# A change to a kernel

A Trainium2 kernel in Tile for eight cores. Each change is traced through the code before it is run; then its result is given, and at the end why.

## The inputs

From the reference program:

~~~python
D_MODEL = 1024
BATCH = 1
SEQ = 256
DEPTH = 1
DEC_BATCH = 1
DEC_SEQ = 1024
PAST_LEN = 128
N_META = 16
ATTN_WIDTH = D_MODEL // 2
POOL_WIDTH = D_MODEL // 2
MIX_WIDTH = ATTN_WIDTH + POOL_WIDTH
N_ATTN_HEADS = 4
ATTN_DV = ATTN_WIDTH // N_ATTN_HEADS
ATTN_DQK = ATTN_DV // 2
QK_COLS = N_ATTN_HEADS * 2 * ATTN_DQK
POOL_WINDOWS = (2, 4, 8, 16)
N_POOL_GROUPS = len(POOL_WINDOWS)
POOL_GROUP = POOL_WIDTH // N_POOL_GROUPS
IN_COLS = 2 * QK_COLS + ATTN_WIDTH + POOL_WIDTH
D_FF = 2816
N_BUCKETS = 32
MAX_DISTANCE = 128
Q_BLOCK = 128
EPS = 1e-6
kernel_name = "hymba_diffattn_pool_macaron_encoder"
_drawn_inputs = setup_float32
def setup_float32(seed: int = 0) -> dict:
    key = jax.random.key(0)
    ks = jax.random.split(key, 32)
    f32 = jnp.float32
    def nrm(k, shape, scale):
        return jax.random.normal(k, shape, f32) * scale
    def gain(k, shape):
        return 1.0 + 0.02 * jax.random.normal(k, shape, f32)
    return {
        "x_prompt": nrm(ks[0], (BATCH, SEQ, D_MODEL), 1.0),
        "x_sample": nrm(ks[1], (DEC_BATCH, DEC_SEQ, D_MODEL), 1.0),
        "meta_tokens": nrm(ks[2], (N_META, D_MODEL), 1.0),
        "rel_bias_table": nrm(ks[3], (N_BUCKETS, N_ATTN_HEADS), 0.5),
        "norm_ffn1": gain(ks[4], (DEPTH, D_MODEL)),
        "ffn1_w_gate": nrm(ks[5], (DEPTH, D_MODEL, D_FF), D_MODEL ** -0.5),
        "ffn1_w_up": nrm(ks[6], (DEPTH, D_MODEL, D_FF), D_MODEL ** -0.5),
        "ffn1_w_down": nrm(ks[7], (DEPTH, D_FF, D_MODEL), D_FF ** -0.5),
        "norm_mix": gain(ks[8], (DEPTH, D_MODEL)),
        "w_in": nrm(ks[9], (DEPTH, D_MODEL, IN_COLS), D_MODEL ** -0.5),
        "lambda_q1": nrm(ks[10], (DEPTH, ATTN_DQK), 0.1),
        "lambda_k1": nrm(ks[11], (DEPTH, ATTN_DQK), 0.1),
        "lambda_q2": nrm(ks[12], (DEPTH, ATTN_DQK), 0.1),
        "lambda_k2": nrm(ks[13], (DEPTH, ATTN_DQK), 0.1),
        "subln_gain": gain(ks[14], (DEPTH, ATTN_DV)),
        "pool_w": nrm(ks[15], (DEPTH, N_POOL_GROUPS, POOL_GROUP, POOL_GROUP), POOL_GROUP ** -0.5),
        "pool_scale": 1.0 + 0.1 * jax.random.normal(ks[16], (DEPTH, POOL_WIDTH), f32),
        "w_out": nrm(ks[17], (DEPTH, MIX_WIDTH, D_MODEL), MIX_WIDTH ** -0.5),
        "norm_ffn2": gain(ks[18], (DEPTH, D_MODEL)),
        "ffn2_w_gate": nrm(ks[19], (DEPTH, D_MODEL, D_FF), D_MODEL ** -0.5),
        "ffn2_w_up": nrm(ks[20], (DEPTH, D_MODEL, D_FF), D_MODEL ** -0.5),
        "ffn2_w_down": nrm(ks[21], (DEPTH, D_FF, D_MODEL), D_FF ** -0.5),
        "norm_final": gain(ks[22], (D_MODEL,)),
    }
def setup_float32(seed=0):
    import zlib
    import numpy as np
    out = dict(_drawn_inputs(seed))
    spreads = {}
    factors = {'norm_ffn1': 5.617,
     'norm_mix': 2.991,
     'lambda_q1': 200.0,
     'subln_gain': 119.135,
     'norm_ffn2': 25.93,
     'norm_final': 22.502,
     'lambda_q2': 64.0,
     'lambda_k2': 33.496,
     'pool_scale': 7.147}
    for name, (base, spread) in spreads.items():
        noise = np.random.default_rng([zlib.crc32(name.encode()), seed]).standard_normal(out[name].shape)
        drawn = base * np.exp(spread * noise) if base else spread * noise
        out[name] = __import__('jax').numpy.asarray(drawn.astype(out[name].dtype))
    for name, factor in factors.items():
        out[name] = (out[name] * factor).astype(out[name].dtype)
    return out
def setup_inputs():
    return {k: jnp.asarray(v).astype(jnp.bfloat16) for k, v in setup_float32(0).items()}
~~~

## The kernel

This version passes the check below. Parts that the changes do not touch are left out, as marked.

~~~python
import math
import numpy as np
import concourse.bass as bass
import concourse.tile as tile
from concourse import mybir
from concourse.replica_groups import get_hbm_peer
BF = mybir.dt.bfloat16
FH = mybir.dt.float16
F32 = mybir.dt.float32
AF = mybir.ActivationFunctionType
ALU = mybir.AluOpType
PSUM = bass.MemoryType.PSUM
CORES8 = ("core_a", "core_b", "hbm")
GROUPS = [list(range(8))]
EPS = 1e-6
LNEXP = "natural_log_exp_and_others"
SILU = "silu_and_others"
NR = 162
NQ = 160
NLINE = 2304
MSCALE = 2.0 ** -6
def input_shard_spec():
    return {
        "x_sample": (None, ("core_a", "core_b"), None),
        "x_prompt": (None, ("core_a", "core_b"), None),
        "meta_tokens": (("core_a", "core_b"), None),
        "ffn1_w_gate": (None, None, "hbm"),
        "ffn1_w_up": (None, None, "hbm"),
        "ffn1_w_down": (None, "hbm", None),
    }
def _bucket(rel):
    ret = np.where(rel > 0, 16, 0)
    n = np.abs(rel)
    nf = np.maximum(n, 1).astype(np.float32)
    large = 8 + (np.log(nf / np.float32(8)) / np.float32(math.log(16.0)) * np.float32(8)).astype(np.int32)
    large = np.minimum(large, 15)
    return ret + np.where(n < 8, n, large)
def _onehot():
    rel = np.arange(NLINE) - 1039
    b = _bucket(rel)
    return (b[None, :] == np.arange(32)[:, None]).astype(np.float32)
def _counts():
    out = np.zeros((8, 4, NQ), np.float32)
    for r in range(8):
        for g, w in enumerate((2, 4, 8, 16)):
            for base, n, length, lo in ((16 + 128 * r, 128, 1040, 0), (16 + 32 * r, 32, 272, 128)):
                pos = base + np.arange(n)
                c = np.clip(pos + w // 2, 0, length) - np.clip(pos - w // 2, 0, length)
                out[r, g, lo:lo + n] = 1.0 / c
    return out.reshape(8, 4 * NQ)
def kernel(tc, ins, outs):
    nc = tc.nc
    act, dve, pe, pool, sp = nc.scalar, nc.vector, nc.tensor, nc.gpsimd, nc.sync
    DOWN = 0.5 / MSCALE
    with tc.tile_pool(name="const", bufs=1) as cp, tc.tile_pool(name="gu", bufs=8) as gup, tc.tile_pool(
        name="dn", bufs=4
    ) as dnp, tc.tile_pool(name="work", bufs=1) as wk, tc.tile_pool(name="rot", bufs=2) as rot, tc.tile_pool(
        name="psO", bufs=2, space=PSUM
    ) as pO, tc.tile_pool(name="psS", bufs=2, space=PSUM) as pS, tc.tile_pool(name="psA", bufs=2, space=PSUM) as pA:
        def bank(pool_):
            return pool_.tile([128, 512], F32, name="bk", tag="t")
        def quads(pool_):
            return pool_.tile([128, 4, 128], F32, name="bk4", tag="t")
        def two():
            return pS.tile([128, 2, 512], F32, name="bk2", tag="t")
        ms_cm = tc.manual_schedule(engines={mybir.EngineType.PE, mybir.EngineType.DVE, mybir.EngineType.Activation, mybir.EngineType.Pool})
        ms_cm.__enter__()
        xs = wk.tile([128, 2, 1024], BF, name="xs", tag="hall")
        xp = wk.tile([68, 1024], BF, name="xp", tag="xp0")
        vecs = cp.tile([38, 128], BF, name="vecs")
# ... lines 71 to 76 left out
        def load_w(nm, c, n=256):
            t = gup.tile([128, 8, 256], BF, name="w", tag="w")
            ld = sp.dma_start(out=t[:, :, 0:n], in_=ins[nm][0].rearrange("(k p) f -> p k f", p=128)[:, :, c * 256:c * 256 + n])
            return t, ld
        def load_gu(pref, c, n=256):
            return [load_w(pref + nm, c, n) for nm in ("_w_gate", "_w_up")]
        def load_dn2(c):
            t = dnp.tile([128, 22, 256], BF, name="wd", tag="wd")
            ld = sp.dma_start(out=t[:], in_=ins["ffn2_w_down"][0].rearrange("(f p) d -> p f d", p=128)[:, :, c * 256:(c + 1) * 256])
            return t, ld
        gu1 = [load_gu("ffn1", c) for c in range(4)]
        idb = cp.tile([128, 128], BF, name="idb")
# ... lines 89 to 93 left out
        idr = cp.tile([128, 128], FH, name="idr")
        pool.memset(idr[:], 1.0)
        pool.affine_select(out=idr[:], in_=idr[:], pattern=[[1, 128]], compare_op=ALU.is_equal, fill=0.0, base=-127, channel_multiplier=1)
        ones = cp.tile([128, 128], BF, name="ones")
        dve.memset(ones[:], 1.0)
        onef = cp.tile([1, 1], F32, name="onef")
        dve.memset(onef[:], 1.0)
        epsc = cp.tile([128, 1], F32, name="epsc")
# ... lines 102 to 105 left out
        tab = cp.tile([32, 4], BF, name="tab")
        pool.dma_start(out=tab[:], in_=ins["rel_bias_table"][:, :])
        oh = wk.tile([32, 1472], BF, name="oh", tag="recv")
        pool.dma_start(out=oh[:, 0:1168], in_=oneh[:, bass.ds(pid * (-128) + 896, 1168)])
        pool.dma_start(out=oh[:, 1168:1472], in_=oneh[:, bass.ds(pid * (-32) + 992, 304)])
        vec2 = cp.tile([30, 128], BF, name="vec2")
# ... lines 112 to 116 left out
        lamv = cp.tile([128, 4, 64], BF, name="lamv")
        for i, nm in enumerate(("lambda_q1", "lambda_k1", "lambda_q2", "lambda_k2")):
            pool.dma_start(out=lamv[:, i, :], in_=ins[nm][:, :].to_broadcast([128, 64]))
        rc = cp.tile([128, 4, NQ], F32, name="rc")
        pool.dma_start(out=rc[:].rearrange("p g t -> p (g t)"), in_=cnts[bass.ds(pid, 1), :].to_broadcast([128, 4 * NQ]))
        pw = cp.tile([128, 4, 128], BF, name="pw")
        pool.dma_start(out=pw[:], in_=ins["pool_w"][0].rearrange("g c d -> c g d"))
        psc = cp.tile([128, 512], BF, name="psc")
        pool.dma_start(out=psc[:], in_=ins["pool_scale"][:, :].to_broadcast([128, 512]))
        pws = cp.tile([128, 4, 128], FH, name="pws")
        gv = cp.tile([128, 38], F32, name="gv")
        gs8 = cp.tile([128, 1], F32, name="gs8")
        def rms_scale(pss, n, name, scaled=True):
            lg = wk.tile([128, n], F32, name="lg" + name, tag="rm")
            act.activation(lg[:], pss, AF.Ln, bias=epsc[:], scale=1.0 / 1024)
            rs = wk.tile([128, n], F32, name="rs" + name, tag="rs")
            ex = act.activation(rs[:], lg[:], AF.Exp, scale=-0.5)
            if not scaled:
                return rs, None, ex
            rm = wk.tile([128, n], F32, name="rm" + name, tag="rm")
            dve.tensor_scalar(out=rm[:], in0=rs[:], scalar1=MSCALE, scalar2=None, op0=ALU.mult)
            return rs, rm, ex
        def ffn_up(src, n, chunks, stats, emit_m, fp, ko=range(8)):
# ... lines 140 to 142 left out
            for (wg, wu), cols in chunks:
                for j in range(cols // 128):
# ... lines 145 to 150 left out
                    t1 = fp.tile([128, n], F32, name="t1")
                    t2 = fp.tile([128, n], F32, name="t2")
                    sg = fp.tile([128, n], F32, name="sg")
# ... lines 154 to 161 left out
        xT = wk.tile([128, 8, 2, NR], BF, name="xT", tag="big0")
        xg = wk.tile([128, 8, N2], FH, name="xg", tag="big1")
        sqx = wk.tile([128, 8, N2], BF, name="sqx", tag="h1")
        m = wk.tile([128, 11, 2, NR], FH, name="m", tag="m")
# ... lines 166 to 171 left out
        f1_cm = tc.tile_pool(name="f1", bufs=2)
        f1 = f1_cm.__enter__()
        if True:
# ... lines 175 to 187 left out
            def stats1():
                pt, k0, k1 = pts.pop()
                act.activation(xT[:, k0:k1], pt[:, 0:k1 - k0], AF.Copy)
                pss = bank(pA)[:, 0:N2]
                for k in range(8):
                    pe.matmul(pss, lhsT=ones[:], rhs=sqx[:, k, :], start=k == 0, stop=k == 7)
                rs, rm, ex = rms_scale(pss, N2, "1")
                act.preload_act_table_set(SILU)
                return rs, rm
            def side_vecs():
                pv2 = two()[:, 0, :].bitcast(BF)
                pe.transpose(pv2[:, 0:29], vec2[0:29, :], idb[0:29, 0:29])
                dve.tensor_copy(gv[:, 8:37], pv2[:, 0:29])
                dve.tensor_scalar(out=gs8[:], in0=gv[:, GS:GS + 1], scalar1=0.8, scalar2=None, op0=ALU.mult)
            lsb = wk.tile([4, 1472], BF, name="lsb", tag="hall")
            lineS = nc.dram_tensor("bias_line_s", [4, 1168], BF)
            lineP = nc.dram_tensor("bias_line_p", [4, 304], BF)
            def side_line():
                for i in range(0, 1472, 1024):
                    n = min(1024, 1472 - i)
                    pl = two()
                    for j in range(0, n, 512):
                        nn = min(512, n - j)
                        pe.matmul(pl[0:4, j // 512, 0:nn], lhsT=tab[:], rhs=oh[:, i + j:i + j + nn], start=True, stop=True)
                    dve.tensor_copy(lsb[:, i:i + n], pl[0:4].rearrange("p b j -> p (b j)")[:, 0:n])
                pool.dma_start(out=lineS[:, :], in_=lsb[:, 0:1168])
                pool.dma_start(out=lineP[:, :], in_=lsb[:, 1168:1472])
            Wr = cp.tile([128, 4, 1040], BF, name="Wr")
            Wpr = cp.tile([128, 272], BF, name="Wpr")
            coef = cp.tile([128, 2], F32, name="coef")
            epso = cp.tile([128, 1], F32, name="epso")
            def lambda_work():
                lp = cp.tile([128, 2, 64], F32, name="lp")
                lsum = cp.tile([128, 2], F32, name="lsum")
                lam = cp.tile([128, 3], F32, name="lam")
                dve.tensor_tensor(out=lp[:], in0=lamv[:, 0::2, :], in1=lamv[:, 1::2, :], op=ALU.mult)
                dve.tensor_reduce(out=lsum[:], in_=lp[:], axis=mybir.AxisListType.X, op=ALU.add)
                le = cp.tile([128, 2], F32, name="le")
# ... lines 226 to 232 left out
                dve.scalar_tensor_tensor(out=epso[:], in0=coef[:, 0:1], scalar=EPS, in1=coef[:, 0:1], op0=ALU.mult, op1=ALU.mult)
            dn1, dn2 = [], []
            win, wvp = {}, []
            def load_wvp(i):
                t = dnp.tile([128, 8, 512], BF, name="wvp", tag="wd")
                wvp.append(t)
                return sp.dma_start(out=t[:], in_=ins["w_in"][0].rearrange("(k p) f -> p k f", p=128)[:, :, i * 512:(i + 1) * 512])
            def chunks1():
                for c in range(6):
                    if c < 4:
                        yield gu1[c], 256
                    else:
                        yield gu1[c], 256 if c < 5 else 128
                    if c == 0:
                        for pt, k0, k1 in pts:
                            act.activation(xT[:, k0:k1], pt[:, 0:k1 - k0], AF.Copy)
                        for i in range(2):
                            t = dnp.tile([128, 11, 512], BF, name="wd1", tag="wd")
                            sp.dma_start(out=t[:], in_=ins["ffn1_w_down"][0].rearrange("(f p) d -> p f d", p=128)[:, :, i * 512:(i + 1) * 512])
                            dn1.append(t)
                        gu1.append(load_gu("ffn1", 4))
                    if c == 2:
                        side_vecs()
                    if c == 3:
                        side_line()
                    if c == 1:
                        gu1.append(load_gu("ffn1", 5, 128))
                    if c >= 2:
                        for i in {2: (2, 3), 3: (0, 1)}.get(c, ()):
# ... lines 262 to 264 left out
            def emit_m1(f, t2, sg):
                for i, off in ((0, par_d * NR), (1, NR - par_d * NR)):
                    dve.tensor_tensor(out=m[:, f, i, :], in0=t2[:, bass.ds(off, NR)], in1=sg[:, bass.ds(off, NR)], op=ALU.mult)
            ffn_up(xg, N2, chunks1(), stats1, emit_m1, f1)
        f1_cm.__exit__(None, None, None)
        h1 = wk.tile([128, 8, NR], F32, name="h1", tag="h1")
        ug = wk.tile([128, 8, NR], FH, name="ug", tag="ug")
        xch = wk.tile([128, 8, NR], F32, name="xch", tag="xch")
        recv = wk.tile([128, 8, NR], F32, name="recv", tag="recv")
        r2 = wk.tile([128, 8, NR], F32, name="r2", tag="h2")
        with tc.collective(replica_groups=GROUPS, shared_outs=[recv[:]], sems=4, alternate_barrier_sems=True) as cc:
            for d in range(8):
                ps = bank((pA, pO)[d % 2])[:, 0:NR]
                for f in range(11):
                    pe.matmul(ps, lhsT=dn1[d // 4][:, f, d % 4 * 128:d % 4 * 128 + 128], rhs=m[:, f, 1, :], start=f == 0, stop=f == 10)
                xc = act.activation(xch[:, d, :], ps, AF.Copy, scale=DOWN)
                if d == 3:
                    xcp = xc
# ... lines 283 to 293 left out
        for i in range(4):
            sl = slice(2 * i, 2 * i + 2)
            radds.append(pool.tensor_tensor(out=r2[:, sl, :], in0=recv[:, sl, :], in1=xT[:, sl, bass.ds(par_p, 1), :].squeeze(2), op=ALU.add))
        pss = bank(pA)[:, 0:NR]
        sq_prev = None
        for d in range(8):
            ps = bank(pO)[:, 0:NR]
            for f in range(11):
                pe.matmul(ps, lhsT=dn1[d // 4][:, f, d % 4 * 128:d % 4 * 128 + 128], rhs=m[:, f, 0, :], start=f == 0, stop=f == 10)
            dve.scalar_tensor_tensor(out=h1[:, d, :], in0=ps, scalar=DOWN, in1=r2[:, d, :], op0=ALU.mult, op1=ALU.add)
            dve.tensor_scalar(out=ug[:, d, :], in0=h1[:, d, :], scalar1=gv[:, G2 + d:G2 + d + 1], scalar2=None, op0=ALU.mult)
            sq = rot.tile([128, NR], BF, name="sqh")
            act.activation(sq[:], h1[:, d, :], AF.Square)
            if sq_prev is not None:
                pe.matmul(pss, lhsT=ones[:], rhs=sq_prev[:], start=d == 1, stop=False)
            sq_prev = sq
        def hold(ld, ins_):
            tc.add_manual_dep(ld.ins, ins_.ins.name, mybir.DependencyInfo(mybir.DependencyClass.Sync, mybir.DependencyReason.DATA), reason="prefetch behind the exchange")
        hold(sp.dma_start(out=Wr[:], in_=bass.AP(lineS, 0, [[1, 128], [1168, 4], [1, 1040]])), xcp)
        for b in range(4):
            hold(sp.dma_start(out=Wpr[32 * b:32 * b + 32, :], in_=bass.AP(lineP, (3 - b) * 304, [[1, 32], [1, 272]])), xcp)
        hold(load_wvp(3), xc)
        def load_wo(j):
            t = dnp.tile([128, 8, 512], BF, name="wo", tag="wd")
            wo.append(t)
            return sp.dma_start(out=t[:], in_=ins["w_out"][0].rearrange("(k p) f -> p k f", p=128)[:, :, j * 512:(j + 1) * 512])
        wo, gu2 = [], []
        def prefetch(c, after):
            gu2.append(load_gu("ffn2", c))
            for _, ld in gu2[c]:
                hold(ld, after)
        prefetch(0, xc)
        hold(load_wo(0), xc)
        kT = [wk.tile([128, 2, 128], FH, name=f"kT{i}") for i in range(2)]
        kpT = wk.tile([128, 4, 34], FH, name="kpT")
        qT = wk.tile([128, 4, NQ], FH, name="qT")
        vsp = wk.tile([128, 2, 512], FH, name="vsp", tag="xp0")
        vs, vp = vsp[:, 0, :], vsp[0:34, 1, :]
        pT = wk.tile([128, 4, NR], FH, name="pT")
        hsrc = wk.tile([128, 4, 34], FH, name="hsrc")
        kall = wk.tile([128, 2, 8, 2, 128], FH, name="kall", tag="big0")
        kpall = wk.tile([128, 8, 4, 34], FH, name="kpall", tag="m")
        vall = wk.tile([128, 8, 512], FH, name="vall", tag="big1")
        vpt = wk.tile([128, 2, 512], FH, name="vpt", tag="xp1")
        vma = wk.tile([16, 512], FH, name="vma")
        hall = wk.tile([128, 10, 4, 34], FH, name="hall", tag="hall")
        dve.memset(hall[:, 9], 0.0)
        cx_cm = tc.collective(replica_groups=GROUPS, shared_outs=[kall[:], kpall[:], vall[:], vpt[:], vma[:], hall[:, 1:9]], sems=8)
        cx = cx_cm.__enter__()
        def gather(i, dst, src, pat):
            cx.remote_dma_broadcast_einops(dst, src, remote_sem=cx.sems[i], repeat=pat)
            cx.wait_inc(cx.sems[i], 16, acquire=[dst])
        def proj(ps, i, n):
            for k in range(8):
                pe.matmul(ps, lhsT=win[i // 2][:, k, i % 2 * 128:i % 2 * 128 + 128], rhs=ug[:, k, 0:n], start=k == 0, stop=k == 7)
        kb = [two() for _ in range(2)]
        ph = [kb[h // 2][:, h % 2, 0:NR] for h in range(4)]
        for k in range(7):
            for h in range(4):
                pe.matmul(ph[h], lhsT=win[2 + h // 2][:, k, h % 2 * 128:h % 2 * 128 + 128], rhs=ug[:, k, :], start=k == 0, stop=False)
            if k == 3:
                pe.matmul(pss, lhsT=ones[:], rhs=sq_prev[:], start=False, stop=True)
        rs2, _, _ = rms_scale(pss, NR, "2", False)
        for h in range(4):
            pe.matmul(ph[h], lhsT=win[2 + h // 2][:, 7, h % 2 * 128:h % 2 * 128 + 128], rhs=ug[:, 7, :], start=False, stop=True)
        for i in range(2):
            dve.tensor_tensor(out=kpT[:, 2 * i:2 * i + 2, :], in0=kb[i][:, :, 128:NR], in1=rs2[:, 128:NR].unsqueeze(1).to_broadcast([128, 2, 34]), op=ALU.mult)
        gather(0, kpall[:], kpT[:], "R p h t -> S p R h t")
        for i in range(2):
            dve.tensor_tensor(out=kT[i][:], in0=kb[i][:, :, 0:128], in1=rs2[:, 0:128].unsqueeze(1).to_broadcast([128, 2, 128]), op=ALU.mult)
            gather(1 + i, kall[:, i], kT[i][:], "R p h t -> S p R h t")
        pc = bank(pA)
        rsc = wk.tile([128, 2], F32, name="rsc")
        for h in range(4):
            pk = bank(pO)
            proj(pk[:, 0:NQ], h, NQ)
            dve.scalar_tensor_tensor(out=qT[:, h, ::-1], in0=pk[:, 0:NQ], scalar=0.125, in1=rs2[:, 0:NQ], op0=ALU.mult, op1=ALU.mult)
            if h == 0:
                pe.matmul(pc[:, 0:1], lhsT=rs2[0:1, 0:128], rhs=onef[:], start=True, stop=True)
                pe.matmul(pc[0:34, 1:2], lhsT=rs2[0:1, 128:NR], rhs=onef[:], start=True, stop=True)
                rcp = dve.tensor_copy(rsc[:, 0:1], pc[:, 0:1])
                dve.tensor_copy(rsc[0:34, 1:2], pc[0:34, 1:2])
        hold(load_wo(1), rcp)
        def project_v(n, c0):
            pvv = bank(pA)
            for k in range(8):
                pe.matmul(pvv[0:n, :], lhsT=ug[:, k, c0:c0 + n], rhs=wvp[0][:, k, :], start=k == 0, stop=k == 7)
            return pvv
        def send_v(i, pvv):
            t, n = ((vs, 128), (vp, 34))[i]
            act.activation(t[0:n, :], pvv[0:n, :], AF.Copy, scale=rsc[0:n, i:i + 1])
            if i == 0:
                gather(6, vall[:], vs, "R p f -> S p R f")
                return
            for j in range(2):
                gather(3 + j, vpt[:, j, :], vp[16 * j:16 * j + 16, :], "R p f -> S (R p) f")
            gather(5, vma[:], vp[32:34, :], "R p f -> S (R p) f")
        mix = wk.tile([128, 8, NQ], FH, name="mix")
        pooled = wk.tile([128, 4, NQ], FH, name="pooled")
        h2 = wk.tile([128, 8, NQ], F32, name="h2", tag="h2")
        xg2 = wk.tile([128, 8, NQ], FH, name="xg2", tag="ug")
        sq2 = wk.tile([128, 8, NQ], BF, name="sq2", tag="xch2")
        gated = []
        with tc.tile_pool(name="att", bufs=2) as at:
            Lm = at.tile([128, 2, 4, 16], F32, name="Lm", bufs=1)
            mmin = at.tile([128, 2, 4], F32, name="mmin", bufs=1)
            class Item:
                def __init__(self, h):
                    self.h, self.P, self.S = h, [None, None], [None, None]
                    self.s = at.tile([128, 2], F32, name="s")
                def mm(self, cs=range(2)):
                    if self.h is None:
                        S = two()
                        self.S = [S, S]
                        for c in range(2):
                            r = slice(64 * c, 64 * c + 64)
                            for h in range(4):
                                b = 32 * (3 - h)
                                pe.matmul(S[b:b + 32, c, 16:272].rearrange("p (r j) -> p r j", r=8), lhsT=qT[r, h, 0:32], rhs=kpall[r, :, h, 0:32], start=True, stop=True, tile_position=(64 * c, b))
                                pe.matmul(S[b:b + 32, c, 0:16], lhsT=qT[r, h, 0:32], rhs=kpall[r, :, h, 32:34], start=True, stop=True, tile_position=(64 * c, b))
                        for h in range(4):
                            for c in range(2):
                                r = slice(64 * c, 64 * c + 64)
                                pe.matmul(S[:, c, 288 + 16 * h:304 + 16 * h], lhsT=qT[r, h, 32:160], rhs=kpall[r, :, h, 32:34], start=True, stop=True)
                        return
                    for c in cs:
                        r = slice(64 * c, 64 * c + 64)
                        self.S[c] = two()
                        for b in range(2):
                            pe.matmul(self.S[c][:, b, :].rearrange("p (r j) -> p r j", r=4), lhsT=qT[r, self.h, 32:160], rhs=kall[r, self.h // 2, 4 * b:4 * b + 4, self.h % 2, :], start=True, stop=True)
                def soft(self, c):
                    S, h = self.S[c], self.h
                    L = at.tile([128, 1040], F32, name="L")
                    mm = at.tile([128, 2], F32, name="mm")
                    self.P[c] = at.tile([128, 1040], FH, name=f"P{c}")
                    if h is None:
                        if c == 0:
                            for i in range(2):
                                dve.scalar_tensor_tensor(out=Lm[:, i], in0=S[:, i, 288:352].rearrange("p (h j) -> p h j", h=4), scalar=-1.0, in1=Wr[:, :, 0:16], op0=ALU.mult, op1=ALU.subtract)
                            dve.tensor_reduce(out=mmin[:], in_=Lm[:], axis=mybir.AxisListType.X, op=ALU.min)
                        dve.tensor_tensor_reduce(out=L[:, 0:272], in0=S[:, c, 0:272], in1=Wpr[:], scale=-1.0, scalar=3.0e38, op0=ALU.add, op1=ALU.min, accum_out=mm[:, 0:1])
                        sc = at.tile([128, 2], F32, name="sc")
                        P = self.P[c]
                        act.activation(P[:, 0:256].rearrange("p (j r q) -> p r j q", j=2, r=8), L[:, 16:272].rearrange("p (r j q) -> p r j q", j=2, r=8), AF.Exp, bias=mm[:, 0:1], scale=-1.0, accum_out=sc[:, 0:1])
                        act.activation(P[:, 256:272], L[:, 0:16], AF.Exp, bias=mm[:, 0:1], scale=-1.0, accum_out=sc[:, 1:2])
                        self.sc = getattr(self, "sc", []) + [sc]
                        return
                    dve.tensor_copy(L[:, 0:16], Lm[:, c, h, :])
                    dve.tensor_tensor_reduce(out=L[:, 16:1040], in0=S[:].rearrange("p b j -> p (b j)"), in1=Wr[:, h, 16:1040], scale=-1.0, scalar=mmin[:, c, h:h + 1], op0=ALU.add, op1=ALU.min, accum_out=mm[:, 1:2])
                    act.activation(self.P[c][:], L[:], AF.Exp, bias=mm[:, 1:2], scale=-1.0, accum_out=self.s[:, c:c + 1])
                def diags(self):
                    if self.h is None:
                        for c in range(2):
                            dve.tensor_tensor(out=self.s[:, c:c + 1], in0=self.sc[c][:, 0:1], in1=self.sc[c][:, 1:2], op=ALU.add)
                    self.dg = []
                    al = at.tile([128, 2], F32, name="al")
                    dve.reciprocal(out=al[:], in_=self.s[:])
                    for c in range(2):
                        t = at.tile([128, 128], FH, name=f"dg{c}")
                        dve.tensor_scalar(out=t[:], in0=idr[:], scalar1=al[:, c:c + 1], scalar2=coef[:, c:c + 1], op0=ALU.mult, op1=ALU.mult)
                        self.dg.append(t)
                def turn(self, grp):
                    if grp == 0:
                        self.aT = at.tile([128, 9, 128], FH, name="aT")
                    groups = [[(0, 128), (128, 128), (256, 16)], [], []] if self.h is None else [
                        [(16 + 128 * i, 128) for i in range(4)], [(16 + 128 * i, 128) for i in range(4, 8)], [(0, 16)]]
                    bl = groups[grp]
                    if not bl:
                        return
                    b0 = 4 * grp
                    if grp == 2:
                        self.po = quads(pO)
                        pa = self.po[:, 2:3]
                    else:
                        pa = (getattr(self, "pa0", None) if grp == 0 else None) or quads(pA)
                    for i, (lo, n) in enumerate(bl):
                        for c in range(2):
                            pe.matmul(pa[0:n, i, :], lhsT=self.P[c][:, lo:lo + n], rhs=self.dg[c][:], start=c == 0, stop=c == 1)
                    full = sum(1 for _, n in bl if n == 128)
                    for i0, i1, n in ((0, full, 128), (full, len(bl), 16)):
                        if i1 > i0:
                            src, dst = pa[0:n, i0:i1, :], self.aT[0:n, b0 + i0:b0 + i1, :]
                            if grp == 1:
                                self.evac1 = lambda src=src, dst=dst: dve.tensor_copy(dst, src)
                            else:
                                act.activation(dst, src, AF.Copy)
                def values(self):
                    if self.h is None:
                        self.po = quads(pO)
                    po = self.po
                    first = None
                    if self.h is None:
                        for h in range(4):
                            for j in range(2):
                                i = pe.matmul(po[:, 0, 32 * h:32 * h + 32], lhsT=vpt[:, j, h * 128:(h + 1) * 128], rhs=self.aT[:, j, 32 * h:32 * h + 32], start=j == 0, stop=False)
                                first = first or i
                            pe.matmul(po[:, 0, 32 * h:32 * h + 32], lhsT=vma[:, h * 128:(h + 1) * 128], rhs=self.aT[0:16, 2, 32 * h:32 * h + 32], start=False, stop=True)
                    else:
                        h = self.h
                        for b in range(8):
                            pe.matmul(po[:, 0, :], lhsT=vall[:, b, h * 128:(h + 1) * 128], rhs=self.aT[:, b, :], start=b == 0, stop=False)
                        pe.matmul(po[:, 0, :], lhsT=vma[:, h * 128:(h + 1) * 128], rhs=self.aT[0:16, 8, :], start=False, stop=True)
                    return first
                def keep(self, n):
                    self.pa0 = quads(pA)
                    for _ in range(n):
                        pe.matmul(self.pa0[:, 0, :], lhsT=ones[:], rhs=ones[:], start=True, stop=True)
                def square(self):
                    self.sq = at.tile([128, 128], BF, name="sqo")
                    act.activation(self.sq[:], self.po[:, 0, :], AF.Square)
                def norm(self):
                    pe.matmul(self.po[:, 1, :], lhsT=ones[:], rhs=self.sq[:], start=True, stop=True)
                def scale(self):
                    lg = at.tile([128, 128], F32, name="lgo")
                    act.activation(lg[:], self.po[:, 1, :], AF.Ln, bias=epso[:], scale=1.0 / 128)
                    self.rs = at.tile([128, 128], F32, name="rso")
                    act.activation(self.rs[:], lg[:], AF.Exp, scale=-0.5)
                def mixed(self):
                    po, rs = self.po, self.rs
                    if self.h is None:
                        dst, a, b = mix[:, 0:4, 128:160], po[:, 0, :].rearrange("p (h i) -> p h i", h=4), rs[:].rearrange("p (h i) -> p h i", h=4)
                    else:
                        dst, a, b = mix[:, self.h, 0:128], po[:, 0, :], rs[:]
                    dve.scalar_tensor_tensor(out=dst, in0=a, scalar=gs8[:], in1=b, op0=ALU.mult, op1=ALU.mult)
            pks = []
            def pool_projection():
                pks.extend([bank(pO)[:, 0:3 * NR].rearrange("p (g t) -> p g t", g=3), bank(pA)[:, 0:NR].unsqueeze(1)])
                for g in range(4):
                    for k in range(8):
                        pe.matmul(pks[g // 3][:, g % 3, :], lhsT=wvp[1][:, k, g * 128:(g + 1) * 128], rhs=ug[:, k, :], start=k == 0, stop=k == 7)
            def pool_send():
                dve.tensor_tensor(out=pT[:, 0:3, :], in0=pks[0], in1=rs2[:].unsqueeze(1).to_broadcast([128, 3, NR]), op=ALU.mult)
                dve.tensor_tensor(out=pT[:, 3:4, :], in0=pks[1], in1=rs2[:].unsqueeze(1), op=ALU.mult)
                for a, b in ((0, 0), (8, 120), (16, 128), (24, 152)):
                    pool.tensor_copy(hsrc[:, :, a:a + 8], pT[:, :, b:b + 8])
                pool.tensor_copy(hsrc[:, :, 32:34], pT[:, :, 160:162])
                gather(7, hall[:, 1:9], hsrc[:], "R p g t -> S p R g t")
                cx_cm.__exit__(None, None, None)
            def pool_branch():
                st = wk.tile([128, 4, 192], F32, name="st", tag="xch")
                pool.tensor_copy(st[:, :, 8:136], pT[:, :, 0:128])
                pool.tensor_copy(st[:, :, 152:184], pT[:, :, 128:160])
                pool.tensor_copy(hall[:, 0, :, 8:16].rearrange("p g (r m) -> p g r m", r=4), hall[:, 5:9, :, 32:34].rearrange("p r g m -> p g r m"))
                pool.tensor_copy(hall[:, 0, :, 24:32], hall[:, 0, :, 8:16])
                for a, d, b in ((0, 0, 8), (136, 2, 0), (144, 0, 24), (184, 2, 16)):
                    pool.tensor_copy(st[:, :, a:a + 8], hall[:, bass.ds(pid + d, 1), :, b:b + 8].squeeze(1))
                cs, width = st, 192
                for g, w in enumerate((2, 4, 8, 16)):
                    half = w // 2
                    nw = width - half
                    nx = wk.tile([128, 4, 192], F32, name=f"pl{g}", tag=("recv", "pl1")[g % 2])
                    pool.tensor_tensor(out=nx[:, g:4, 0:nw], in0=cs[:, g:4, 0:nw], in1=cs[:, g:4, half:half + nw], op=ALU.add)
                    cs, width = nx, nw
                    tmp = wk.tile([128, NQ], F32, name="ptmp")
                    pool.tensor_tensor(out=tmp[:, 0:128], in0=nx[:, g, 8 - half:136 - half], in1=rc[:, g, 0:128], op=ALU.mult)
                    pool.tensor_tensor(out=tmp[:, 128:160], in0=nx[:, g, 152 - half:184 - half], in1=rc[:, g, 128:160], op=ALU.mult)
                    pool.tensor_tensor(out=pooled[:, g, :], in0=tmp[:], in1=pT[:, g, 0:NQ], op=ALU.subtract)
            def pool_mix():
                for b in range(2):
                    pg = quads(pA)
                    for i in range(2):
                        pe.matmul(pg[:, 2 * i:2 * i + 2, :].rearrange("p a b -> p (a b)")[:, 0:NQ], lhsT=pws[:, 2 * b + i, :], rhs=pooled[:, 2 * b + i, :], start=True, stop=True)
                    act.activation(mix[:, 4 + 2 * b:6 + 2 * b, :], pg[:].rearrange("p (i a) b -> p i (a b)", i=2)[:, :, 0:NQ], AF.Copy)
            acc = {}
            def w_out(ks, ds, first, last):
                for d in ds:
                    for k in ks:
                        pe.matmul(acc[d], lhsT=wo[d // 4][:, k, d % 4 * 128:d % 4 * 128 + 128], rhs=mix[:, k, :], start=first and k == ks[0], stop=last and k == ks[-1])
            def add(src, d, n, base):
                dve.tensor_tensor(out=h2[:, d:d + n, :], in0=src, in1=base[:, d:d + n, 0:NQ], op=ALU.add)
            items = [Item(None)] + [Item(h) for h in range(4)]
            ALLBUT3 = (4, 5, 6, 7, 0, 1, 2)
            items[0].mm()
            items[1].mm((0,))
            pvp = project_v(34, 128)
            items[0].soft(0)
            items[0].soft(1)
            send_v(1, pvp)
            items[1].mm((1,))
            pvs = project_v(128, 0)
            items[1].soft(0)
            send_v(0, pvs)
            items[0].diags()
            items[0].turn(0)
            items[2].mm((0,))
            items[1].soft(1)
            pool_projection()
            items[2].mm((1,))
            first = items[0].values()
            items[0].square()
            items[1].keep(4)
            prefetch(1, first)
            prefetch(2, first)
            for j in range(2):
                dn2.append(load_dn2(j))
                hold(dn2[j][1], first)
            prefetch(3, first)
            for i in range(1, 5):
                prev, cur = items[i - 1], items[i]
                nxt = items[i + 1] if i < 4 else None
                if nxt:
                    nxt.soft(0)
                cur.diags()
                if i == 1:
                    pool_send()
                if i < 3:
                    items[i + 2].mm((0,))
                prev.norm()
                if i == 4:
                    prev.scale()
                    prev.mixed()
                cur.turn(0)
                cur.turn(1)
                if i < 4:
                    prev.scale()
                cur.turn(2)
                if nxt:
                    nxt.soft(1)
                if i < 3:
                    items[i + 2].mm((1,))
                if i == 1:
                    pool_branch()
                if i == 3:
                    pool_mix()
                cur.evac1()
                if i == 4:
                    w_out((0, 1), range(4), False, False)
                    late = bank(pO)
                    acc[5] = late[:, 0:NQ]
                    w_out(ALLBUT3, (5,), True, True)
                cur.values()
                cur.square()
                if i < 4:
                    prev.mixed()
                if i < 3:
                    nxt.keep(6)
                if i == 3:
                    accs = [two() for _ in range(2)]
                    acc.update({d: accs[d // 2][:, d % 2, 0:NQ] for d in range(4)})
                    w_out((4, 5, 6, 7), range(4), True, False)
            w_out((2,), range(4), False, False)
            cur.norm()
            acc[4] = late[:, NQ:2 * NQ]
            acc[6], acc[7] = bank(pA)[:, 0:NQ], bank(pA)[:, 0:NQ]
            w_out(ALLBUT3, (4, 6, 7), True, False)
            cur.scale()
            add(acc[5], 5, 1, h1)
            cur.mixed()
            def finish(d, n=2):
                act.activation(xg2[:, d, :], h2[:, d, :], AF.Copy, scale=gv[:, G3 + d:G3 + d + 1])
                pool.tensor_scalar(out=xg2[:, d + 1, :], in0=h2[:, d + 1, :], scalar1=gv[:, G3 + d + 1:G3 + d + 2], scalar2=None, op0=ALU.mult)
                act.activation(sq2[:, d:d + n, :], h2[:, d:d + n, :], AF.Square)
            w_out((3,), (4,), False, True)
            acc[5] = late[:, 2 * NQ:3 * NQ]
            w_out((3,), (5,), True, True)
            w_out((3,), (0, 1, 2, 3, 6, 7), False, True)
            add(acc[4], 4, 1, h1)
            add(acc[5], 5, 1, h2)
            finish(4)
            for b in range(2):
                add(accs[b][:, :, 0:NQ], 2 * b, 2, h1)
                finish(2 * b)
            for d in (6, 7):
                add(acc[d], d, 1, h1)
            finish(6)
        m2 = wk.tile([128, 22, NQ], FH, name="m2", tag="m")
        HG = NQ // 2
        with tc.tile_pool(name="fin", bufs=2) as fp:
            ys = [fp.tile([HG, 1026], BF, name=f"ys{g}", bufs=1) for g in range(2)]
            ya = [wk.tile([HG, 8, 1026], BF, name=f"ya{g}", tag=f"big{g}") for g in range(2)]
# ... lines 664 to 666 left out
            def chunks2():
                for c in range(11):
                    if c + 4 < 11 and c:
                        gu2.append(load_gu("ffn2", c + 3))
                    elif c == 7:
                        gu2.append(load_gu("ffn2", 10))
                    if c in (0, 4):
                        dn2.append(load_dn2(2 + c // 4))
                    yield gu2[c], 256
            def emit_m2(f, t2, sg):
                dve.tensor_tensor(out=m2[:, f, :], in0=t2[:], in1=sg[:], op=ALU.mult)
            def stats2():
                pss = two()[:, 0, 0:NQ]
                for n, d in enumerate(KORD):
                    pe.matmul(pss, lhsT=ones[:], rhs=sq2[:, d, :], start=n == 0, stop=n == 7)
                rs3, rm3, ex = rms_scale(pss, NQ, "3")
                act.preload_act_table_set(SILU)
                return rs3, rm3
            KORD = (4, 5, 0, 1, 2, 3, 6, 7)
            ffn_up(xg2, NQ, chunks2(), stats2, emit_m2, fp, KORD)
            def back(g, d, z, sq, ssn):
# ... lines 688 to 693 left out
                if d == 7:
                    lg = rot.tile([HG, 1], F32, name="lgx")
                    act.activation(lg[:], ssn[0:HG, :], AF.Ln, bias=epsc[0:HG], scale=1.0 / 1024)
                    rs = rot.tile([HG, 1], F32, name="rsx")
                    act.activation(rs[:], lg[:], AF.Exp, scale=-0.5)
                    dve.tensor_copy(ys[g][:, 1024:1025], rs[:])
                    dve.tensor_tensor(out=ys[g][:, 1025:1026], in0=rs[:], in1=ys[g][:, 1024:1025], op=ALU.subtract)
# ... lines 701 to 705 left out
            def out_rows(g, pairs):
                t = ya[g]
                if g not in rsas:
                    rsas[g] = fp.tile([HG, 8], F32, name="rsa")
# ... lines 710 to 713 left out
                for q in pairs:
                    for r in (2 * q, 2 * q + 1):
                        if r in (3, 5, 7):
                            act.activation(t[:, r, 0:1024], t[:, r, 0:1024], AF.Copy, scale=rsa[:, r:r + 1])
                        else:
                            dve.tensor_scalar(out=t[:, r, 0:1024], in0=t[:, r, 0:1024], scalar1=rsa[:, r:r + 1], scalar2=None, op0=ALU.mult)
                    rr = slice(2 * q, 2 * q + 2)
                    if g == 0:
                        sp.dma_start(out=os_[0:80, rr, :], in_=t[:, rr, 0:1024])
                    else:
                        sp.dma_start(out=os_[80:128, rr, :], in_=t[0:48, rr, 0:1024])
                        sp.dma_start(out=op_[:, rr, :], in_=t[48:80, rr, 0:1024])
            pend = None
            for g in range(2):
                c0 = HG * g
                tails.append(two())
                ssn = tails[g][:, 1, 0:1]
                for d in range(8):
                    ps = bank((pO, pA)[d % 2])
                    for f in range(22):
                        pe.matmul(ps[:, 0:HG], lhsT=dn2[d // 2][0][:, f, d % 2 * 128:d % 2 * 128 + 128], rhs=m2[:, f, c0:c0 + HG], start=f == 0, stop=f == 21)
                    h3 = rot.tile([128, HG], F32, name="h3")
                    dve.scalar_tensor_tensor(out=h3[:], in0=ps[:, 0:HG], scalar=DOWN, in1=h2[:, d, c0:c0 + HG], op0=ALU.mult, op1=ALU.add)
                    sq = rot.tile([128, HG], BF, name="sqf")
                    act.activation(sq[:], h3[:], AF.Square)
                    z = rot.tile([128, HG], BF, name="z")
# ... lines 740 to 751 left out
~~~

## The check

Each version is built for the chip and then run in the instruction-level simulator with its race detector on. The run must end, and the outputs must be finite and agree with the reference within bounds. A version can fail by a data race, a semaphore race, a deadlock, NaN or inf, wrong values, a read of memory that it has not written, or a refusal by the build. The simulator fills memory that was never written with NaN and refuses most reads of bytes that still belong to an earlier tile. Tile gives a tile its slot at its first write; tiles of one tag take their slots in the order in which the code first writes them, while other ready work may be reordered; a deadlock over slots is found when the kernel is built. The race detector takes semaphore waits and drains, with what follows from them, as order. Queue order serves between TensorE's matmuls and transposes, except in the row-tile case below; on another engine it does not order a compute instruction's write after an earlier compute instruction's read, whatever the distance. It also counts as data races, when nothing orders them, two engines on one PSUM bank and 32-partition quadrant, reads included; two matmuls from different row tiles of one tiling mode into one bank and quadrant; and two Pool instructions in which different Q7 cores both read or both write the same 16 partitions, the cores being counted from each operand's start partition. A wait on an engine's compute instruction covers its earlier compute instructions. Most reads of SBUF or PSUM bytes last written under another tensor's name are refused, padding included.

## Change 1, to the kernel above

~~~diff
--- before.py
+++ after.py
@@ -454,7 +454,7 @@
                         self.dg.append(t)
                 def turn(self, grp):
                     if grp == 0:
-                        self.aT = at.tile([128, 9, 128], FH, name="aT")
+                        self.aT = at.tile([128, 9, 128], FH, name="aT") if self.h is not None else at.tile([128, 3, 128], FH, name="aTp", bufs=1)
                     groups = [[(0, 128), (128, 128), (256, 16)], [], []] if self.h is None else [
                         [(16 + 128 * i, 128) for i in range(4)], [(16 + 128 * i, 128) for i in range(4, 8)], [(0, 16)]]
                     bl = groups[grp]
@@ -478,8 +478,6 @@
                             else:
                                 act.activation(dst, src, AF.Copy)
                 def values(self):
-                    if self.h is None:
-                        self.po = quads(pO)
                     po = self.po
                     first = None
                     if self.h is None:
@@ -491,7 +489,8 @@
                     else:
                         h = self.h
                         for b in range(8):
-                            pe.matmul(po[:, 0, :], lhsT=vall[:, b, h * 128:(h + 1) * 128], rhs=self.aT[:, b, :], start=b == 0, stop=False)
+                            i = pe.matmul(po[:, 0, :], lhsT=vall[:, b, h * 128:(h + 1) * 128], rhs=self.aT[:, b, :], start=b == 0, stop=False)
+                            first = first or i
                         pe.matmul(po[:, 0, :], lhsT=vma[:, h * 128:(h + 1) * 128], rhs=self.aT[0:16, 8, :], start=False, stop=True)
                     return first
                 def keep(self, n):
@@ -504,7 +503,7 @@
                 def norm(self):
                     pe.matmul(self.po[:, 1, :], lhsT=ones[:], rhs=self.sq[:], start=True, stop=True)
                 def scale(self):
-                    lg = at.tile([128, 128], F32, name="lgo")
+                    lg = at.tile([128, 128], F32, name="lgo", bufs=1)
                     act.activation(lg[:], self.po[:, 1, :], AF.Ln, bias=epso[:], scale=1.0 / 128)
                     self.rs = at.tile([128, 128], F32, name="rso")
                     act.activation(self.rs[:], lg[:], AF.Exp, scale=-0.5)
@@ -516,9 +515,12 @@
                         dst, a, b = mix[:, self.h, 0:128], po[:, 0, :], rs[:]
                     dve.scalar_tensor_tensor(out=dst, in0=a, scalar=gs8[:], in1=b, op0=ALU.mult, op1=ALU.mult)
             pks = []
-            def pool_projection():
-                pks.extend([bank(pO)[:, 0:3 * NR].rearrange("p (g t) -> p g t", g=3), bank(pA)[:, 0:NR].unsqueeze(1)])
-                for g in range(4):
+            def pool_projection(gs):
+                if 0 in gs:
+                    pks.append(bank(pO)[:, 0:3 * NR].rearrange("p (g t) -> p g t", g=3))
+                else:
+                    pks.append(bank(pA)[:, 0:NR].unsqueeze(1))
+                for g in gs:
                     for k in range(8):
                         pe.matmul(pks[g // 3][:, g % 3, :], lhsT=wvp[1][:, k, g * 128:(g + 1) * 128], rhs=ug[:, k, :], start=k == 0, stop=k == 7)
             def pool_send():
@@ -528,6 +530,7 @@
                     pool.tensor_copy(hsrc[:, :, a:a + 8], pT[:, :, b:b + 8])
                 pool.tensor_copy(hsrc[:, :, 32:34], pT[:, :, 160:162])
                 gather(7, hall[:, 1:9], hsrc[:], "R p g t -> S p R g t")
+            def end_exchange():
                 cx_cm.__exit__(None, None, None)
             def pool_branch():
                 st = wk.tile([128, 4, 192], F32, name="st", tag="xch")
@@ -570,67 +573,76 @@
             items[0].soft(1)
             send_v(1, pvp)
             items[1].mm((1,))
+            items[1].soft(0)
+            items[2].mm((0,))
+            items[0].diags()
             pvs = project_v(128, 0)
-            items[1].soft(0)
+            items[1].soft(1)
             send_v(0, pvs)
-            items[0].diags()
+            items[2].mm((1,))
             items[0].turn(0)
-            items[2].mm((0,))
-            items[1].soft(1)
-            pool_projection()
-            items[2].mm((1,))
-            first = items[0].values()
-            items[0].square()
-            items[1].keep(4)
-            prefetch(1, first)
-            prefetch(2, first)
-            for j in range(2):
-                dn2.append(load_dn2(j))
-                hold(dn2[j][1], first)
-            prefetch(3, first)
             for i in range(1, 5):
-                prev, cur = items[i - 1], items[i]
+                prev, cur = items[i - 1] if i > 1 else None, items[i]
                 nxt = items[i + 1] if i < 4 else None
                 if nxt:
                     nxt.soft(0)
                 cur.diags()
-                if i == 1:
-                    pool_send()
-                if i < 3:
-                    items[i + 2].mm((0,))
-                prev.norm()
+                if i == 2:
+                    items[4].mm((0,))
+                if prev:
+                    prev.norm()
                 if i == 4:
                     prev.scale()
                     prev.mixed()
                 cur.turn(0)
                 cur.turn(1)
-                if i < 4:
+                if 1 < i < 4:
                     prev.scale()
                 cur.turn(2)
+                if i == 1:
+                    items[3].mm((0,))
+                    pool_projection(range(3))
                 if nxt:
                     nxt.soft(1)
-                if i < 3:
-                    items[i + 2].mm((1,))
-                if i == 1:
-                    pool_branch()
+                if i == 2:
+                    items[4].mm((1,))
                 if i == 3:
                     pool_mix()
                 cur.evac1()
                 if i == 4:
+                    items[0].scale()
+                    items[0].mixed()
+                    w_out((4, 5, 6, 7), (0, 1), True, False)
                     w_out((0, 1), range(4), False, False)
                     late = bank(pO)
                     acc[5] = late[:, 0:NQ]
                     w_out(ALLBUT3, (5,), True, True)
-                cur.values()
+                first = cur.values()
                 cur.square()
-                if i < 4:
+                if i == 1:
+                    items[3].mm((1,))
+                    pool_projection((3,))
+                    pool_send()
+                    end_exchange()
+                    pool_branch()
+                    prefetch(1, first)
+                    prefetch(2, first)
+                    for j in range(2):
+                        dn2.append(load_dn2(j))
+                        hold(dn2[j][1], first)
+                    prefetch(3, first)
+                if 1 < i < 4:
                     prev.mixed()
-                if i < 3:
+                if i == 2:
                     nxt.keep(6)
                 if i == 3:
                     accs = [two() for _ in range(2)]
                     acc.update({d: accs[d // 2][:, d % 2, 0:NQ] for d in range(4)})
-                    w_out((4, 5, 6, 7), range(4), True, False)
+                    items[0].po = accs[0][:, 0, 128:512].rearrange("p (i t) -> p i t", t=128)
+                    items[0].values()
+                    items[0].square()
+                    w_out((4, 5, 6, 7), (2, 3), True, False)
+                    items[0].norm()
             w_out((2,), range(4), False, False)
             cur.norm()
             acc[4] = late[:, NQ:2 * NQ]
@@ -670,8 +682,8 @@
                         gu2.append(load_gu("ffn2", c + 3))
                     elif c == 7:
                         gu2.append(load_gu("ffn2", 10))
-                    if c in (0, 4):
-                        dn2.append(load_dn2(2 + c // 4))
+                    if c in (0, 7):
+                        dn2.append(load_dn2(2 + c // 7))
                     yield gu2[c], 256
             def emit_m2(f, t2, sg):
                 dve.tensor_tensor(out=m2[:, f, :], in0=t2[:], in1=sg[:], op=ALU.mult)
~~~

### Trace

1. Hunks in order.
   - `turn`: item 0 gets its own tag `aTp`, [128,3,128] FH, one slot.
   - `values`: the `quads(pO)` for item 0 goes, and heads now return `first`.
   - `scale`: `lgo` drops to one slot.
   - `pool_projection(gs)`: split into a pO part and a pA part.
   - `pool_send` and `end_exchange`: the collective's exit is separated.
   - Schedule: the pre-loop order changes. Item 0's values, square and norm move to i=3, and its scale and mixed to i=4. Its `po` becomes `accs[0][:, 0, 128:512]`. Pool projection, send, branch and prefetches move to i=1. `w_out((4, 5, 6, 7), (0, 1))` moves to i=4.
   - `chunks2`: the last `dn2` load moves from c=4 to c=7.

2. `aTp`. Item 0's `turn(0)` has blocks of 128, 128 and 16 columns, b0=0, full=2. Act writes `aT[0:128, 0:2]` and `aT[0:16, 2:3]`. `values` reads `aT[:, j, ...]` for j=0,1 and `aT[0:16, 2, ...]`. All of it is written under that name, and three blocks suffice. Space: aTp adds 768 bytes per partition and `lgo` gives back 512, so 256 bytes net; growth is small.

3. `po` in the accumulator bank. `accs[0][:, 0, 128:512]` is 384 columns, split into three of 128. `po[:, 0]` is columns 128–255 and `po[:, 1]` is 256–383. `acc[0]` is columns 0–159 of the same bank, so columns 128–159 overlap. Does anything write acc[0] while item 0 still needs its values? At i=3 only `w_out((4, 5, 6, 7), (2, 3), True, False)` runs, in the two banks of `accs[1]`. At i=4 `items[0].scale()` and `items[0].mixed()` come before `w_out((4, 5, 6, 7), (0, 1), True, False)`. The overlapping write is to the same tile, so Tile's dependency tracking makes PE wait for the DVE read of `mixed`. That read itself needs `rs` from Act, so the Act read of `po[:, 1]` is finished too.

4. Written-bits of that bank. The Trainium skill's PSUM page says a `first_mm` matmul clears the bits of the whole 2 KiB bank over its quadrants, but not the data. Item 0's four head groups each run start to stop in sequence, so a later start only clears finished groups. `norm` starts and stops a group at columns 256–383 after the values are complete. Then `acc[0]` starts at k=4, adds 5–7, then `(0, 1)`, `(2,)` and `(3,)` without a start. Nobody else starts in that bank afterwards. acc[1], acc[2] and acc[3] each have their own bank and exactly one start.

5. Bank conflict between engines there: Act's `square` reads `po[:, 0]` after the values matmuls, and `norm` needs `self.sq`, so its write follows the Act read. No unordered pair remains.

6. `mix` contents. `w_out((0, 1), range(4), ...)` reads all 160 columns of mix[0] and mix[1]. Columns 128–159 of mix 0–3 come from `items[0].mixed()`, just above it. mix[0] and mix[1], columns 0–127, come from items 1 and 2, mixed at i=2 and i=3. mix[2] is mixed at the top of i=4 by `prev.mixed()`. mix 4–7 come from `pool_mix` at i=3. Every read has its writer earlier.

7. pS slots (two tiles).
   - Before the loop: item 0 and item 1 c0 fill both. Item 1 c1 follows item 0's softs. `items[2].mm((0,))` follows `items[1].soft(0)`. `items[2].mm((1,))` follows `items[1].soft(1)`.
   - i=1: item 3 c0 follows `items[2].soft(0)`, and c1 follows `nxt.soft(1)`.
   - i=2: item 4 likewise.
   - i=3: the two `accs` follow both softs of item 4.
   - Each release precedes its allocation.

8. pA slots.
   - `pvp` and `pvs` are released by the two `send_v` copies. Item 0's turn needs only pvp's release, and item 1's `turn(0)` needs pvs's.
   - `turn(1)` takes the bank that item 0's Act copies freed.
   - `pool_projection((3,))` comes after item 1's Act evacuation of group 0, and `evac1` has been called too.
   - At i=2 the turns need `evac1` of item 1 and `pool_send`'s read of `pks[1]`, both earlier.
   - `keep(6)` at i=2 gives item 3 its `pa0`; the other items fall back to `quads(pA)` through `getattr`.
   - At i=3 `pool_mix` stands before `evac1`, so `pa` of group 1 may still be held; even then its two tiles can take turns in the other bank, the first being freed by the Act copy.

9. pO slots. i=1: item 1's `po` and the three-group projection. i=2: item 2's `po` takes the projection's bank, released by `pool_send`. i=3: item 3's takes item 1's, released by `prev.mixed()` at i=2. i=4: item 4's and `late` follow the mixed calls of items 2 and 3. No request waits on a later release.

10. SBUF slots in `at`.
    - `s`: item 1's is written first, then item 0's in `diags`, whose reciprocal frees it before item 2's soft.
    - `P0`/`P1`: item 2 needs item 0's, read by `turn(0)` before the loop.
    - `sqo`: the order is items 1, 2, 3, 0, 4. Item 0 needs item 2's, read by norm at i=3's top; item 4 takes item 0's, read by `items[0].norm()` at the end of i=3.
    - `lgo`: one slot, written and read by Act inside one `scale`, so the next call can follow.
    - `rso`: each is consumed by a `mixed` before two more are made.

11. Pool projection indices: the first call appends `pks[0]`, with g//3=0 for 0–2; the second appends `pks[1]`, g=3. `pool_send` follows both.

12. The collective. Gathers still run 0–7, one semaphore each, with a wait of 16. Does item 1's read of `vall` inside the open collective lack an order? `gather(6, vall[:], ...)` ends in `acquire=[dst]` before the loop. Could cores block each other? Gather 7 now sits behind item 1's values, which wait for the peers' gather 6; those depend on nothing past that point. `pool_branch` still follows `pool_send`, whose gather 7 ends in `acquire=[dst]`, so `hall` is acquired.

13. Prefetches. `first` at i=1 is item 1's first value matmul, non-None. `load_dn2(0)` and `(1)` come after the last reads of `wvp`, so the `wd` slots can be freed. In `chunks2`, 2 + 0//7 = 2 and 2 + 7//7 = 3: dn2 gets indices 2 and 3, and `wo` is finished by then.

14. Left-out lines include where `lambda_work` is called. `coef` is read by item 0's `diags`, now somewhat earlier relative to `project_v`; Tile orders that read provided the call comes first, as its definition in the first phase suggests.

15. Weighing: no fault is found. The riskiest new access is item 0's output in columns 128–255 of acc[0]'s bank, closed by `items[0].mixed()` standing before the first `w_out` into acc[0]. Expected forecast: the version passes, with a small remainder for SBUF space and unseen lines.

Verdict before the run: it passes the check (chance of passing: 85 in 100).

### Result

The version passed the check.

## Why change 1 passed

A near version read memory that it had not written, or went out of bounds:

~~~text
concourse.bass_interp.WorkerFailure: Worker process crashed during simulation: 2 (exit code 1), 3 (exit code 1), 6 (exit code 1), 7 (exit code 1)
Worker 2 raised RuntimeError: Attempt to read data for sbuf tensor vma_1426 (id: 120) accessed memory that's uninitialized
(The other workers' errors are in this exception's `raised`, and on stderr.)
~~~

From that version to this one:

~~~diff
--- before.py
+++ after.py
@@ -569,16 +569,17 @@
             items[0].mm()
             items[1].mm((0,))
-            pvs = project_v(128, 0)
+            pvp = project_v(34, 128)
             items[0].soft(0)
             items[0].soft(1)
+            send_v(1, pvp)
             items[1].mm((1,))
+            items[1].soft(0)
+            items[2].mm((0,))
+            items[0].diags()
+            pvs = project_v(128, 0)
+            items[1].soft(1)
             send_v(0, pvs)
-            items[1].soft(0)
-            items[0].diags()
-            items[2].mm((0,))
+            items[2].mm((1,))
             items[0].turn(0)
-            items[1].soft(1)
-            items[2].mm((1,))
-            pool_projection(range(3))
             for i in range(1, 5):
                 prev, cur = items[i - 1] if i > 1 else None, items[i]
@@ -601,5 +602,5 @@
                 if i == 1:
                     items[3].mm((0,))
-                    pool_projection((3,))
+                    pool_projection(range(3))
                 if nxt:
                     nxt.soft(1)
@@ -621,7 +622,6 @@
                 if i == 1:
                     items[3].mm((1,))
+                    pool_projection((3,))
                     pool_send()
-                    pvp = project_v(34, 128)
-                    send_v(1, pvp)
                     end_exchange()
                     pool_branch()
~~~

The place most easily broken is the order between the meta values' gather and their first reader. Moving item 0's `values()` to i=3 makes item 1's head branch the first to read that buffer: `lhsT=vma[:, h * 128:(h + 1) * 128]` at i=1. Its bytes come only from `gather(5, vma[:], vp[32:34, :], ...)` inside `send_v(1, pvp)`. In this version `send_v(1, pvp)` stands before the loop, so `cx.wait_inc(cx.sems[i], 16, acquire=[dst])` is declared first and the read waits for all 16 counts.

The near version called `project_v(34, 128)` and `send_v(1, pvp)` only at i=1, after `cur.values()`. The rule, a settled fact about the eight-core tools, is that `wait_inc`, as called here, only declares a count, and of the accesses of the acquired buffer only later ones wait for it. Item 1's read came earlier in the code, so nothing held it, and worker 2's message names `vma` as uninitialized. `vpt` is sent by the same `send_v(1, ...)`, but its reader, item 0's `values()`, runs at i=3, after the send in either version. That fits the message naming `vma`.

The shared accumulator bank is safe too: `items[0].mixed()` precedes the first `w_out` into `acc[0]`. The pass settles nothing about a chip.

The trace in hindsight. The forecast was right. One detail of step 1 is false: `pool_send` and `pool_branch` already stood at i=1 in the kernel above and only moved later within it; the other steps hold. The trace missed the deciding access, though. Step 12 checks only `vall` under gather 6 and says item 1's values "wait for the peers' gather 6". They also wait for gather 5 through `vma`, whose first read moved from item 0 to item 1. The conclusion holds because `send_v(1, pvp)` also precedes the loop, but the trace does not show it, and step 15 names the accumulator bank as the riskiest access instead. Steps 3 to 5 on that bank recount correctly: `acc[0]` covers columns 0–159 and `po[:, 0]` covers 128–255. Step 14 rested on a left-out call of `lambda_work`; the pass agrees with its assumption. Step 15's doubt about SBUF space is settled for this build.

To carry over. When a reorder gives a gathered buffer a new first reader, check for each buffer that reader touches that the gather and its `wait_inc(..., acquire=[dst])` stand earlier in the code, since only later accesses wait.
